# A change to a kernel

A Trainium2 kernel in raw Bass. Each change is traced through the code before it is run; then its result is given, and at the end why.

## The inputs

From the reference program:

~~~python
D_MODEL = 1024
BATCH = 1
SEQ = 256
DEPTH = 2
HEAD_DIM = 64
RMS_EPS = 1e-6
ROPE_THETA = 10000.0
Q_BLOCK = 128
N_BRANCHES = 3
BRANCH_WIDTH = 512
SSM_WIDTH = BRANCH_WIDTH
SSM_GROUP = 16
SSM_GROUPS = SSM_WIDTH // SSM_GROUP
SSM_STATE = 64
DT_MIN = 0.001
DT_MAX = 0.1
NSA_HEADS = 8
NSA_KV_HEADS = 2
NSA_GROUP = NSA_HEADS // NSA_KV_HEADS
NSA_WIDTH = NSA_HEADS * HEAD_DIM
NSA_KV_COLS = 3 * 2 * NSA_KV_HEADS * HEAD_DIM
NSA_GATE_COLS = 3 * NSA_HEADS
CMP_LEN = 32
CMP_STRIDE = 16
CMP_HIDDEN = 128
SEL_LEN = 64
SEL_TOPK = 16
WINDOW = 512
FORCE_BONUS = 1e6
SB_HEADS = 8
SB_WIDTH = SB_HEADS * HEAD_DIM
D_FF = 2816
CONV_WIDTH = 3
IN_WIDTH = SSM_WIDTH + NSA_WIDTH + NSA_KV_COLS + NSA_GATE_COLS + 3 * SB_WIDTH + N_BRANCHES * D_MODEL
kernel_name = "hybrid_s5_nsa_stickbreak_gated_merge"
~~~

The reference program's inputs, by name, type and shape:

~~~text
x: float32 [1, 256, 1024]
norm_mix: float32 [2, 1024]
w_in: float32 [2, 1024, 6424]
ssm_lam_re: float32 [2, 32, 64]
ssm_lam_im: float32 [2, 32, 64]
ssm_log_step: float32 [2, 32]
ssm_b_re: float32 [2, 32, 64, 16]
ssm_b_im: float32 [2, 32, 64, 16]
ssm_c_re: float32 [2, 32, 16, 64]
ssm_c_im: float32 [2, 32, 16, 64]
ssm_d: float32 [2, 32, 16]
ssm_w_glu: float32 [2, 512, 512]
cmp_w1_k: float32 [2, 32, 64, 128]
cmp_w2_k: float32 [2, 128, 64]
cmp_pos_k: float32 [2, 32, 64]
cmp_w1_v: float32 [2, 32, 64, 128]
cmp_w2_v: float32 [2, 128, 64]
cmp_pos_v: float32 [2, 32, 64]
w_branch: float32 [2, 3, 512, 1024]
w_out: float32 [2, 1024, 1024]
norm_ffn: float32 [2, 1024]
ffn_w_up: float32 [2, 1024, 5632]
ffn_conv_w: float32 [2, 3, 5632]
ffn_conv_b: float32 [2, 5632]
ffn_w_down: float32 [2, 2816, 1024]
norm_final: float32 [1024]
~~~

## The kernel

This version passes the check below. Parts that the changes do not touch are left out, as marked.

~~~python
from contextlib import ExitStack
import concourse.bass as bass
from concourse import mybir
F32 = mybir.dt.float32
F32R = mybir.dt.float32r
ALU = mybir.AluOpType
ACT = mybir.ActivationFunctionType
AX = mybir.AxisListType.X
P = 128
D = 1024
T = 256
DEPTH = 2
# ... lines 13 to 15 left out
HD = 64
SCALE = HD ** -0.5
HEADS = 8
CH = 512
JC = CH // P
# ... lines 21 to 25 left out
F = 2816
# ... lines 27 to 60 left out
BY_ROW = ({i for i, p in enumerate(PLAN) if p[0] in ("vg", "wide", "branch", "out")}
          | {C_FFN + 4 + 3 * c for c in range(STEPS - 1)} | {CHUNKS - 1})
PIECES = [(i, e) for i in range(CHUNKS) for e in range(2)]
PIECE_OF = {at: s for s, at in reversed(list(enumerate(PIECES)))}
# ... lines 65 to 71 left out
U_VG, U_K, U_Q, U_U, U_FILL = 0, 2, 4, 6, 8
# ... lines 73 to 76 left out
UNITS = U_FFN + 2 * STEPS
# ... lines 78 to 91 left out
SB_Z = {s: k for k, s in enumerate((25, 29, 34, 39))}
# ... lines 93 to 99 left out
S5_T = {s + 1: p for s, p in S5_X.items()}
S5_G = {s + 2 + e: 2 * p + e for s, p in S5_X.items() for e in range(2)}
S5_Y = {s + 5 + (p == 5): p // 2 for s, p in S5_X.items() if p % 2}
TABLE = {0: (4, 10, 5, 6), 1: (4, 10, 6, 7), 2: (10, ST, 5, 6), 3: (10, ST, 6, 7)}
# ... lines 104 to 118 stand in the diff
C_W2, C_B = 0, 44
def constants():
    import numpy as np
# ... lines 122 to 140 stand in the diff
        k[:, K_CMASK + 16 * t:K_CMASK + 16 * t + NC] = np.where(ends[None, :] <= i[:, None] + P * t, 0.0, NEG)
    for w in range(2):
        k[:, K_PAR + w] = ((i // GCH) % 2 == w)
        k[:, K_NPAR + w] = -k[:, K_PAR + w]
        k[:, K_HALF + w] = (i // STATES == w)
    k[i, K_SUM + i % 32] = 1.0
# ... lines 147 to 150 left out
    def __init__(self, sem, name, per_round, start=0, rounds=DEPTH):
        self.sem, self.name, self.per_round, self.start, self.made = sem, name, per_round, start, 0
        self.total = per_round * rounds
    def up(self, n=1):
        self.made += n
        return n
    def last(self):
        return self.start + self.made
    def at(self, r, k):
        return r * self.per_round + (self.start + k)
def build(nc, x, norm_mix, w_in, ssm_lam_re, ssm_lam_im, ssm_log_step, ssm_b_re, ssm_b_im,
# ... lines 162 to 164 left out
    with ExitStack() as ctx:
        def sb(name, shape, dtype=F32):
            return ctx.enter_context(nc.sbuf_tensor(name, shape, dtype))
# ... lines 168 to 170 left out
        def sem(name, per_round=0, start=0, rounds=DEPTH):
            t = Tally(ctx.enter_context(nc.semaphore(name)), name, per_round, start, rounds)
            tallies.append(t)
            return t
        ring = sb("ring", [P, RING, SLOT])
        kon = sb("kon", [P, K_ALL])
# ... lines 177 to 194 left out
        w2 = sb("w2", [P, 2, HD])
        uT = sb("uT", [P, JC, T])
        qr = sb("qr", [P, 4, T])
        kr = sb("kr", [P, 4, T])
# ... lines 199 to 204 left out
        vc = sb("vc", [P, 4, HD])
# ... lines 206 to 216 left out
        oN, oB, oS, yT = qr, sbk, sbq, uT
# ... lines 218 to 226 left out
        work = sb("work", [P, 3, 2, 2 * T])
        pr = work[:, 0:2]
        pT = work[:, 2]
        sbw = [work[:, e] for e in range(2)]
        sbp = kr[:, :, :].rearrange("p (h b) t -> p h (b t)", h=2)
# ... lines 232 to 235 left out
        ups = [kr[:, 2 * i:2 * i + 2, :] for i in range(2)]
        ones_row = kr[0:1, 0, 0:P]
        cv = work[:, 0]
        aT = work[:, 1]
# ... lines 240 to 246 stand in the diff
        bbt = s5h[:, 3, :, :].rearrange("p c (t i) -> p c t i", i=GCH)
        CN = cnat[:, :, :, :].rearrange("p c j q -> p (c j q)").rearrange("p (j q) -> p j q", j=JC)
        bx = gate[:, 0:4, :].rearrange("p a b -> p (a b)").rearrange("p (c t i) -> p c t i", c=2, t=ST)
        cx = gate[:, 4:8, :].rearrange("p a b -> p (a b)").rearrange("p (c j q) -> p c j q", c=2, j=JC)
# ... lines 251 to 259 left out
        pjs = [ctx.enter_context(nc.psum_tensor(f"pj{i}", [P, 2, 512], F32)) for i in range(2)]
        pj = [pjs[i][:, 0, :] for i in range(2)]
        bX = [bank(f"bX{i}") for i in range(2)]
        bY = pjs[1][:, 1, :]
        bA = bank("bA")
        bB = bank("bB")
        bO = pjs[0][:, 1, :]
        across_banks = [bX[0], bX[1], bA, bB]
# ... lines 268 to 272 left out
        consts_in = sem("consts_in")
# ... lines 274 to 279 left out
        pair_in = [sem(f"pair_in{i}", 16 * n) for i, n in enumerate(SIDES)]
# ... lines 281 to 296 left out
        unit_out = [sem(f"unit_out{i}", UNITS // 2, 1) for i in range(2)]
# ... lines 298 to 314 left out
        tab_ready = sem("tab_ready")
        bx_ready = sem("bx_ready", 2)
        cx_ready = sem("cx_ready", 2)
        bx_clear = sem("bx_clear")
# ... lines 319 to 325 stand in the diff
        hq_done = sem("hq_done", 2)
        hq_out = sem("hq_out", 2)
        hid_done = sem("hid_done", 2)
        hid_ready = sem("hid_ready", 2)
# ... lines 330 to 377 left out
        ident = kon[:, K_ID:K_ID + P]
        def chunk_at(l, i):
            return landed[i % RING].at(l, 16 * (i // RING + 1))
        def summed(n):
# ... lines 382 to 385 left out
            if U_K <= n < U_FILL + 4:
                return w_used, 2 * (n + 1)
            if n < U_K:
# ... lines 389 to 423 left out
            return slice(CH * h, CH * h + CH)
        def order(n, t, h):
            return 1 + (2 * h + t if n % 2 else 2 * t + h)
        def turned_bank(t, h):
# ... lines 428 to 433 stand in the diff
        def tiles_of(ap, l):
            return ap[:, ST * l:ST * l + ST]
        def w3(ap):
            return ap.rearrange("p (t o) -> p t o", o=1).broadcast_to([P, ST, GCH])
        block = ctx.enter_context(nc.Block())
        @block.sync
        def _(sp):
            sp.dma_start(xr[:, 0, :], xd[:, 0, :]).then_inc(x_in[0].sem, 16)
            sp.dma_start(kon[:, K_ID:K_ID + P], consts[:, K_ID:K_ID + P]).then_inc(ident_in.sem, 16)
# ... lines 443 to 460 left out
            def load(l, i):
# ... lines 462 to 469 left out
                elif kind == "vg":
                    dst = dst[:, 0:JC * VG].rearrange("p (k n) -> p k n", k=JC)
                    src = row(w_in, l)[:, CH * at[0]:CH * at[0] + CH, :].rearrange("l (k p) n -> p (l k) n", p=P)
                    for n, c in enumerate((C_KV + 384, C_KV + 640)):
# ... lines 474 to 487 left out
                else:
# ... lines 489 to 491 left out
                    if b == 1:
                        src = w.rearrange("l (s k p) n -> s p (l k) n", p=HD, s=2)
                        sp.dma_start(dst[0:HD], src[0]).then_inc(upper_in[h].sem, upper_in[h].up(16))
                        dst, src = dst[HD:P], src[1]
# ... lines 496 to 504 left out
            def load_ffn(l, i, part, c, turn=0, times=1):
# ... lines 506 to 512 left out
                else:
                    first = F if part == "value" else 0
                    src = row(ffn_w_up, l)[:, :, bass.ds(c * 256 + first, 256)].rearrange(
# ... lines 516 to 534 left out
            def load_mats(l):
                for r, w in enumerate((ssm_b_re, ssm_b_im)):
                    mat_in(bnat[:, r], row(w, l).rearrange("l (t w) p i -> (w p) (l t) i", w=2))
                for r, w in enumerate((ssm_c_re, ssm_c_im)):
                    mat_in(cnat[:, r], row(w, l).rearrange("l (j q) i p -> (q i) (l j) p", j=JC))
                for r, w in enumerate((cmp_w2_k, cmp_w2_v)):
                    mat_in(w2[:, r], row(w, l).rearrange("l e d -> (l e) d"))
            for l in range(DEPTH):
# ... lines 543 to 545 left out
                if l == 0:
                    sp.dma_start(kon[:, P:K_ALL], consts[:, P:K_ALL]).then_inc(consts_in.sem, 16)
# ... lines 548 to 554 left out
                for i in range(5, C_FFN):
# ... lines 556 to 562 left out
                    if i == I_Y + 4:
                        u = U_GLU - 1
                        sp.wait_ge(unit_out[u % 2].sem, unit_out[u % 2].at(l, u // 2 + 1))
                        sp.sem_inc(passed.sem, 1)
                        sp.dma_start(g_ffn, row(norm_ffn, l).broadcast_to([P, D]))\
                            .then_inc(g_in[0].sem, g_in[0].up(16))
                        after = norm_mix[l + 1:l + 2, :] if l < DEPTH - 1 else norm_final.rearrange("(o d) -> o d", o=1)
                        sp.dma_start(g_next, after.broadcast_to([P, D])).then_inc(g_in[1].sem, g_in[1].up(16))
# ... lines 571 to 585 left out
                with sp.Fori(0, LOOP) as j:
                    for e in range(2):
                        for n, part in enumerate(("gate", "value", "down")):
# ... lines 589 to 603 left out
        def _(pe):
            def mm(o, a, b, start, stop):
                return nc.tensor.matmul(o, a, b, start=start, stop=stop, skip_group_check=True)
            def tiles(n, lhs, rhs, kt, halves=(0, 1)):
                for m in halves:
                    for k in range(kt):
                        ins = mm(pj[n % 2][:, T * m:T * m + T], lhs(m, k), rhs(k), k == 0, k == kt - 1)
                if 1 in halves:
                    ins.then_inc(unit_done.sem, unit_done.up())
            def piece(l, s, o, turn=0):
                pe.wait_ge(w_lo.sem, w_lo.at(l, s + 1) + turn)
                hi, lo = (w[:, s % SPLIT, :].rearrange("p (k n) -> p k n", k=KD) for w in (wh, wl))
                for k in range(KD):
                    mm(o, hi[:, k, :], hh[:, k, :], k == 0, False)
                    mm(o, hi[:, k, :], hl[:, k, :], False, False)
                    ins = mm(o, lo[:, k, :], hh[:, k, :], False, k == KD - 1)
                return ins
            def across(l, s, t, o, first, n, start, stop):
                hi, lo = (w[:, s % SPLIT, 0:2 * n].rearrange("p (k n) -> p k n", k=2) for w in (wh, wl))
                c = slice(P * t, P * t + P)
                for k in range(2):
                    mm(o, hl[:, first + k, c], hi[:, k, :], start and k == 0, False)
                    mm(o, hh[:, first + k, c], lo[:, k, :], False, False)
                    ins = mm(o, hh[:, first + k, c], hi[:, k, :], False, stop and k == 1)
                return ins
            def wide(l, s, r, n, first, at=None):
                pe.wait_ge(w_lo.sem, w_lo.at(l, s + 1))
                for t in range(NT):
                    if r == 0:
                        pe.wait_ge(unit_out[t].sem, unit_out[t].at(l, n // 2))
                    if at:
                        pe.wait_ge(h_ready.sem, h_ready.at(l, at[t]))
                    ins = across(l, s, t, pj[t][:, :], first, CH, r == 0, r == 3)
# ... lines 637 to 639 left out
            def branch_rows(l, s, e, t, n, first):
                if t == 0:
                    pe.wait_ge(w_lo.sem, w_lo.at(l, s + 1))
                if e == 0:
                    pe.wait_ge(unit_out[t].sem, unit_out[t].at(l, n // 2))
                ins = across(l, s, t, pj[t][:, :], first + 2 * e, CH, e == 0, e == 1)
# ... lines 646 to 661 left out
            def idle(n, o=bY):
                for _ in range(n):
                    mm(o[:, 0:P], ident, ident, True, True)
            pe.wait_ge(ones_set.sem, 1)
            pe.wait_ge(g_row.sem, 16)
            for h in range(2):
                mm(first_gain[h], ones_row, g_next[0:1, half(h)], True, True).then_inc(g_spread.sem, 1)
            pe.wait_ge(ident_in.sem, 16)
            idle(4)
            for l in range(DEPTH):
                turn_normed(2 * l, 0)
                if l == 0:
                    pe.wait_ge(step_row.sem, 2)
                    nc.tensor.transpose(bO[:, 0:P], stP, ident).then_inc(lam_turned.sem, 1)
# ... lines 676 to 678 left out
                for t in range(NT):
                    pe.wait_ge(unit_out[t].sem, unit_out[t].at(l, 0))
# ... lines 681 to 694 left out
                    vg(s, 1)
                vg(3, 0)
                vg(3, 1)
                def narrow(n):
# ... lines 699 to 709 stand in the diff
                        pe.wait_ge(rows_in.sem, rows_in.at(l, 16 * 11))
                        for m, part in enumerate((stA, stB, stC)):
                            nc.tensor.transpose(bY[:, P * m:P * m + P], part, ident)\
                                .then_inc(par_turned.sem, par_turned.up())
                if l == 0:
# ... lines 715 to 725 stand in the diff
                    kind, *at = FILL[f]
                    n = U_FILL + f
                    if kind in ("sbv", "gate"):
                        r = 2 * (at[-1] % 2) + odd
                        wide(l, S_FILL + q, r, n - n % 2, 2 * r)
                    elif kind == "glu":
                        if odd == 0:
                            pe.wait_ge(unit_out[n % 2].sem, unit_out[n % 2].at(l, n // 2))
# ... lines 734 to 746 left out
                    else:
                        if odd == 0:
                            pe.wait_ge(unit_out[n % 2].sem, unit_out[n % 2].at(l, n // 2))
                        piece(l, S_FILL + q, pj[n % 2][:, T * odd:T * odd + T]).then_inc(w_used.sem, w_used.up())
                def cmp_hidden(r):
                    if r == 0:
                        pe.wait_ge(rot_ready.sem, rot_ready.at(l, 4))
# ... lines 754 to 756 left out
                    for a in range(L2):
                        c = 32 * (a % 4)
                        ins = nc.tensor.matmul((bA, bB)[r][c:c + 32, 0:P],
# ... lines 760 to 762 left out
                def cmp_sum(r):
                    pe.wait_ge(hq_out.sem, hq_out.at(l, r + 1))
                    mm((bA, bB)[r][:, P:P + 32], hp[:, r, :], kon[:, K_SUM:K_SUM + 32], True, True)\
                        .then_inc(hid_done.sem, hid_done.up())
                def cmp_out():
                    for r in range(2):
                        pe.wait_ge(hid_ready.sem, hid_ready.at(l, r + 1))
                        for s in range(2):
                            hs = hid[:, r, NC * s:NC * s + NC]
                            if r == 0:
                                ins = mm(bO[HD * s:HD * s + HD, 0:NC], w2[:, 0, :], hs, True, True)
                            else:
                                for t in range(NT):
                                    row = 32 * (2 * s + t)
                                    ins = nc.tensor.matmul(bB[row:row + NC, 64:64 + HD], hs, w2[:, 1, :], start=True,
                                                           stop=True, skip_group_check=True, tile_position=(0, row))
                        ins.then_inc(kc_done.sem, kc_done.up())
                def cmp_scores():
                    pe.wait_ge(kc_ready.sem, kc_ready.at(l, 1))
                    for i in range(4):
                        for t in range(NT):
                            c = 16 * (NT * i + t)
                            for s in range(2):
                                ins = mm((bA, bO)[s][:, c:c + NC], qr[HD * s:HD * s + HD, i, P * t:P * t + P],
                                         kc[HD * s:HD * s + HD, 0:NC], True, True)
                    ins.then_inc(cs_done.sem, cs_done.up())
                def cmp_turn():
                    pe.wait_ge(cp_ready.sem, cp_ready.at(l, 1))
                    for i in range(4):
                        ins = nc.tensor.transpose(bO[:, P * i:P * i + P],
                                                  cE[:, 4 * i:4 * i + 4, :].rearrange("p a b -> p (a b)"), ident)
                    ins.then_inc(pc_done.sem, pc_done.up())
                def s5_operands():
                    for r in range(2):
                        pe.wait_ge(bx_ready.sem, bx_ready.at(l, r + 1))
                        for j in range(JC):
                            ins = nc.tensor.transpose(bX[r][:, P * j:P * j + P],
                                                      bx[:, r, 4 * j:4 * j + 4, :].rearrange("p a b -> p (a b)"), ident)
                        ins.then_inc(bc_turned.sem, bc_turned.up())
                    for r in range(2):
# ... lines 803 to 805 left out
                        for j in range(JC):
                            ins = nc.tensor.transpose((bY, bX[0])[r][:, P * j:P * j + P], cx[:, r, j, :], ident)
                        ins.then_inc(bc_turned.sem, bc_turned.up())
                def nsa_scores(m):
# ... lines 810 to 815 left out
                    for s in range(2):
                        rows = slice(HD * s, HD * s + HD)
                        ins = mm((bA, bB)[s][:, 0:2 * w], qr[rows, i, P * t:P * t + P], kr[rows, 1:3, 0:w], True, True)
                    ins.then_inc(s_done.sem, s_done.up())
                def nsa_turn(r):
# ... lines 821 to 826 left out
                    for n in range(4):
                        s, c = (ROUNDS[r - 1] == m, n) if m % 2 else (n // 2, n % 2)
                        ins = nc.tensor.transpose(bO[:, P * n:P * n + P], pr[:, m % 2, int(s), P * c:P * c + P], ident)
# ... lines 830 to 836 left out
                def nsa_values(m):
# ... lines 838 to 840 left out
                    outs = [bY[HD * s:HD * s + HD, T + P * t:T + P * t + P] for s in range(2)]
                    for s in range(2):
                        mm(outs[s], vc[:, 2 * s + t, :], pcT[:, i, :], True, False)
                    for b in range(2):
                        for k in range(t + 1):
                            for s in range(2):
                                src = pT[:, s, P * (2 * b + k):P * (2 * b + k) + P] if t else \
                                    pT[:, 0, P * (2 * s + b):P * (2 * s + b) + P]
                                ins = mm(outs[s], vn[:, k, b, HD * s:HD * s + HD], src, False, b == 1 and k == t)
                    ins.then_inc(v_done.sem, v_done.up())
                    in_y["o"] += t
                def sb_scores(k):
                    if k == 0:
                        for f in (4, 5):
                            n = U_FILL + f
                            pe.wait_ge(unit_out[n % 2].sem, unit_out[n % 2].at(l, n // 2 + 1))
# ... lines 857 to 859 left out
                    for e in range(2):
                        rows = slice(HD * e, HD * e + HD)
                        mm((bA, bB)[e][:, 0:T], sbk[rows, k, 0:P], sbq[rows, k, :], True, False)
                    for e in range(2):
                        rows = slice(HD * e, HD * e + HD)
                        ins = mm((bA, bB)[e][:, T:T + P], sbk[rows, k, P:T], sbq[rows, k, P:T], False, False)
# ... lines 866 to 888 left out
                def s5_inputs(p):
                    if p == 0:
                        pe.wait_ge(unit_out[0].sem, unit_out[0].at(l, 4))
                        pe.wait_ge(unit_out[1].sem, unit_out[1].at(l, 4))
# ... lines 893 to 952 left out
                for h in range(2):
                    for r in range(4 - 2 * h):
                        first = 2 * r + JC if r < 2 else 2 * r - JC
                        wide(l, S_OUT + 4 * h + r, r, U_OUT + 2 * h, first,
# ... lines 957 to 973 left out
                def up(s, n, turn=0, times=1):
                    pe.wait_ge(unit_out[n % 2].sem, unit_out[n % 2].at(l, n // 2) + turn * 2)
                    for m in range(2):
                        pe.wait_ge(w_lo.sem, w_lo.at(l, s + m + 1) + turn * TURN)
                        hi, lo = (w[:, (s + m) % SPLIT, :].rearrange("p (k n) -> p k n", k=KD) for w in (wh, wl))
                        o = pjs[n % 2][:, m, :].rearrange("p (c t) -> p c t", c=2)
                        for k in range(KD):
                            if s + m == S_FFN and k % JC == 0:
                                pe.wait_ge(h_ready.sem, h_ready.at(l, 11 + k // JC))
                            mm(o, hi[:, k, :], h2[:, :, k, :], k == 0, False)
                        for k in range(KD):
                            ins = mm(o[:, 0, :], lo[:, k, :], hh[:, k, :], False, k == KD - 1)
                        ins.then_inc(w_used.sem, 1)
                        w_used.made += times
                def down(s, k, t, h, start, stop):
                    o, c = across_banks[2 * t + h][:, :], slice(T * k + P * t, T * k + P * t + P)
                    hi, lo = (w[:, (s + k) % SPLIT, half(h)] for w in (wh, wl))
                    mm(o, al[:, c], hi, start, False)
                    mm(o, ah[:, c], lo, False, False)
                    return mm(o, ah[:, c], hi, False, stop)
# ... lines 994 to 1016 left out
                pe.wait_ge(unit_out[0].sem, unit_out[0].at(l, n // 2 + 1))
                idle(6, bO)
# ... lines 1019 to 1032 left out
        def _(a):
# ... lines 1034 to 1049 left out
                A(turned(hh, t, k), turned_bank(t, h), ACT.Copy).then_inc(h_hi.sem, h_hi.up())
            def load_root():
                A(one[:, 0:1], one[:, 1:2], ACT.Sqrt)
            def copy_out(l, n, dst, func=ACT.Copy, scale=1.0):
                t, k = summed(n)
# ... lines 1055 to 1060 stand in the diff
                if kind_of(i) == "branch" and i < I_Y + 2:
                    a.wait_ge(upper_in[i - I_Y].sem, upper_in[i - I_Y].at(l, 16))
                if i < len(SIDES):
                    a.wait_ge(pair_in[i].sem, pair_in[i].at(l, 16 * SIDES[i]))
                a.wait_ge(w_used.sem, w_used.at(l, s + 1 - SPLIT) + turn * TURN)
# ... lines 1066 to 1068 left out
            def spread_c():
                a.wait_ge(mats_in.sem, mats_in.at(0, 16 * 6))
                a.wait_ge(consts_in.sem, 16)
                for c, mask in enumerate((K_PAR, K_NPAR)):
                    for w in range(2):
                        ins = A(cx[:, c, :, STATES * w:STATES * w + STATES], cnat[:, c], ACT.Copy,
                                scale=kon[:, mask + w:mask + w + 1])
                    ins.then_inc(cx_ready.sem, cx_ready.up())
            a.wait_ge(setup.sem, 5)
            for l in range(DEPTH):
# ... lines 1079 to 1099 left out
                if l == 0:
# ... lines 1101 to 1103 left out
                    A(lam, bO[:, 0:L_ST], ACT.Copy).then_inc(lam_ready.sem, 1)
                    A(of_layers(step), bO[:, L_ST:P].rearrange("p (l r) -> p l r", l=DEPTH)[:, :, 0:ST], ACT.Exp)\
# ... lines 1106 to 1110 left out
                if l == 0:
                    a.wait_ge(ang_ready.sem, 2)
                    A(sn, red, ACT.Sin)
                    A(sh, red, ACT.Sin, scale=0.5).then_inc(sin_ready.sem, 1)
                for t in range(NT):
# ... lines 1116 to 1118 left out
                    A(ng[:, t, :], pj[t][:, 2 * P:VG], ACT.Copy).then_inc(unit_out[t].sem, unit_out[t].up())
                    split_hi(l, 5 + t)
                for t in range(NT):
                    a.wait_ge(unit_out[t].sem, unit_out[t].at(l, 1))
                A(ng[:, :, :], ng[:, :, :], ACT.Tanh, scale=0.5).then_inc(ng_ready.sem, ng_ready.up())
                for n, dst in enumerate((kr[:, 0:2, :], kr[:, 2:4, :], qr[:, 0:2, :], qr[:, 2:4, :],
                                         uT[:, 0:2, :], uT[:, 2:4, :]), U_K):
                    split_hi(l, 2 * n + 3)
                    copy_out(l, n, dst)
# ... lines 1128 to 1133 stand in the diff
                            .then_inc(par_ready.sem, par_ready.up())
                def branch_hi(dst, src):
                    A(hh[:, dst, :], src, ACT.Copy).then_inc(b_hi.sem, b_hi.up())
                for q in range(SLOTS):
# ... lines 1138 to 1144 left out
                    if q in NSA_C:
# ... lines 1146 to 1150 left out
                        A(pT[:, r % 3 // 2, :], bO[:, :], ACT.Copy).then_inc(t_ready.sem, t_ready.up())
# ... lines 1152 to 1172 left out
                    if q in SB_M:
                        k = SB_M[q]
                        a.wait_ge(r_done.sem, r_done.at(l, k + 1))
                        for e in range(2):
                            ins = A(sbw[k % 2][:, e, 0:384], (bA, bB)[e][:, 0:384], ACT.Exp)
                        ins.then_inc(w_exp.sem, w_exp.up())
                    if q in SB_A:
# ... lines 1180 to 1186 left out
                        for e in range(2):
                            ins = A(w[:, e, :], (bA, bB)[e][:, 0:384], ACT.Abs)
# ... lines 1189 to 1224 left out
                    if q == CMP_HID:
                        for r in range(2):
                            a.wait_ge(hq_done.sem, hq_done.at(l, r + 1))
                            A(hp[:, r, :], (bA, bB)[r][:, 0:P], ACT.Copy).then_inc(hq_out.sem, hq_out.up())
                    if q == CMP_HID + 1:
                        for r in range(2):
                            a.wait_ge(hid_done.sem, hid_done.at(l, r + 1))
                            A(hid[:, r, 0:2 * NC].rearrange("p (g n) -> p g n", g=2),
                              (bA, bB)[r][:, P:P + 32].rearrange("p (g n) -> p g n", g=2)[:, :, 0:NC], ACT.Gelu_apprx_tanh)\
                                .then_inc(hid_ready.sem, hid_ready.up())
                    if q == CMP_OUT:
                        a.wait_ge(kc_done.sem, kc_done.at(l, 1))
                        A(kc[:, 0:NC], bO[:, 0:NC], ACT.Copy).then_inc(kc_ready.sem, kc_ready.up())
                        a.wait_ge(kc_done.sem, kc_done.at(l, 2))
                        for r in range(0, P, 32):
                            ins = A(vc[r:r + NC, r // 32, :], bB[r:r + NC, 64:64 + HD], ACT.Copy)
                        ins.then_inc(kc_ready.sem, kc_ready.up())
                    if q == CMP_S:
                        for n in range(4):
                            a.wait_ge(bc_turned.sem, bc_turned.at(l, n + 1))
                            src = (bX[0], bX[1], bY, bX[0])[n]
# ... lines 1246 to 1253 left out
                    if q == CMP_T + 1:
                        a.wait_ge(pc_done.sem, pc_done.at(l, 1))
                        A(pcT[:, :, :], bO[:, :].rearrange("p (i t) -> p i t", i=4), ACT.Copy)\
# ... lines 1257 to 1295 left out
                def ffn_step(c, cc, turn=0, times=1):
# ... lines 1297 to 1309 left out
                    a.wait_ge(unit_out[n % 2].sem, unit_out[n % 2].at(l, n // 2 + 1) + turn * 2)
# ... lines 1311 to 1336 left out
        def _(v):
# ... lines 1338 to 1347 left out
            v.sem_inc(unit_out[0].sem, 1)
            v.sem_inc(unit_out[1].sem, 1)
# ... lines 1350 to 1360 left out
            def norm_rows(n, t):
                v.wait_ge(root_ready.sem, root_ready.at(n, t + 1))
                nc.vector.reciprocal(rstd[:, t:t + 1], rstd[:, t:t + 1]).then_inc(dve_step.sem, dve_step.up())
                v.wait_ge(dve_step.sem, dve_step.last())
# ... lines 1365 to 1381 left out
            def x_out(l, t, h):
# ... lines 1383 to 1386 left out
                STT(xq, pj[t][:, :], 0.5, xq, ALU.mult, ALU.add).then_inc(unit_out[t].sem, unit_out[t].up())
                v.wait_ge(unit_out[t].sem, unit_out[t].at(l, n // 2 + 1))
# ... lines 1389 to 1391 left out
            def merge(l, n, b, q):
                u = gate_unit(b, q)
                v.wait_ge(unit_out[u % 2].sem, unit_out[u % 2].at(l, u // 2 + 1))
# ... lines 1395 to 1404 left out
                STT(dst, gates[:, b, t, half(h)], 1.0, pj[t][:, :], ALU.add, ALU.mult)\
                    .then_inc(unit_out[n % 2].sem, unit_out[n % 2].up())
            def stepped(ins):
                ins.then_inc(dve_step.sem, dve_step.up())
                v.wait_ge(dve_step.sem, dve_step.last())
# ... lines 1410 to 1422 left out
            def turns():
# ... lines 1424 to 1429 left out
                nc.vector.tensor_copy(tab[:, 1, :, 0], tiles_of(sn, 0))
                TT(ar, mag, cs, ALU.mult)
                TT(ai, mag, sn, ALU.mult)
# ... lines 1433 to 1446 left out
            def table(tmp, lo, hi, first, last):
                m = hi - lo
                tc, tn = tab[:, 0, lo:hi, :], tab[:, 1, lo:hi, :]
                for e in range(first, last):
                    n = 1 << e
                    both, turned_both = tab[:, 0:2, lo:hi, :], tmp[:, :, 0:m, 0:n]
                    cn = tab[:, 0:1, lo:hi, n - 1:n].broadcast_to([P, 2, m, n])
                    nn = tab[:, 1:2, lo:hi, n - 1:n].broadcast_to([P, 2, m, n])
# ... lines 1455 to 1458 left out
            def s5_b():
                v.wait_ge(mats_in.sem, mats_in.at(0, 16 * 6))
                f, g = w3(tiles_of(fr, 0)), w3(tiles_of(fi, 0))
                f, g = (e.rearrange("p (c t) i -> p c t i", c=1).broadcast_to([P, 2, ST, GCH]) for e in (f, g))
# ... lines 1463 to 1471 left out
            for l in range(DEPTH):
# ... lines 1473 to 1479 left out
                if l == 0:
                    v.wait_ge(lam_in.sem, 64)
                    for w in range(DEPTH):
                        rows = slice(L_ST + 32 * w, L_ST + 32 * w + ST)
                        nc.vector.tensor_copy(
                            stP[rows, :].rearrange("t (w p) -> t w p", w=2),
                            lstep[rows, :].rearrange("t (w o) -> t w o", o=1).broadcast_to([ST, 2, HD]))\
# ... lines 1487 to 1525 left out
                split_lo(l, 10)
                if l == 0:
                    s5_b()
                for s in range(11, 13):
# ... lines 1530 to 1544 stand in the diff
                    if n == 1:
                        split_lo(l, 14)
                    if n:
                        split_lo(l, 14 + n)
                v.wait_ge(rot_ready.sem, rot_ready.at(l, 4))
                v.wait_ge(unit_out[1].sem, unit_out[1].at(l, 2))
# ... lines 1551 to 1554 left out
                for c, (src, own, sw) in enumerate(((kr[:, 0, :], *k_pos), (kr[:, 3, :], *v_pos))):
                    rows = src.rearrange("p (m w) -> p m w", w=CSTR)
                    for g in range(2):
                        for w in range(2):
                            pos = (own if g == w else sw)[HD * g:HD * g + HD, :]
                            for b in range(2):
                                h8 = L2 // 2
                                ins = TT(blk[HD * w:HD * w + HD, c, g, 0:NC, h8 * b:h8 * b + h8],
                                         rows[HD * g:HD * g + HD, b:b + NC, w::2],
                                         pos[:, h8 * b:h8 * b + h8].rearrange("p (o a) -> p o a", o=1)
                                         .broadcast_to([HD, NC, h8]), ALU.add)
# ... lines 1566 to 1574 left out
                def cmp_softmax():
                    v.wait_ge(cs_done.sem, cs_done.at(l, 1))
                    def per_key(n):
                        return cm[:, n, :].rearrange("p (n o) -> p n o", o=1).broadcast_to([P, NSA, NC])
                    cmask = kon[:, K_CMASK:K_CMASK + 16 * NT].rearrange("p (o t c) -> p o t c", o=1, t=NT)
                    for s in range(2):
                        raw = (bA, bO)[s][:, 0:8 * NSA].rearrange("p (i t c) -> p i t c", i=4, c=16)
                        ins = TT(cS.rearrange("p (i s t) c -> p i s t c", i=4, s=2)[:, :, s, :, :],
                                 raw[:, :, :, 0:NC], cmask[:, :, :, 0:NC].broadcast_to([P, 4, NT, NC]), ALU.add)
                    ins.then_inc(dve_step.sem, dve_step.up())
                    v.wait_ge(dve_step.sem, dve_step.last())
                    nc.vector.tensor_reduce(cm[:, 0, :], cS, AX, ALU.max).then_inc(dve_step.sem, dve_step.up())
                    v.wait_ge(dve_step.sem, dve_step.last())
                    TS(cm[:, 0, :], cm[:, 0, :], 0.1 * NEG, None, ALU.max).then_inc(dve_step.sem, dve_step.up())
                    v.wait_ge(dve_step.sem, dve_step.last())
                    TT(cS, cS, per_key(0), ALU.subtract).then_inc(cs_ready.sem, cs_ready.up())
                    v.wait_ge(ce_ready.sem, ce_ready.at(l, 1))
                    nc.vector.tensor_reduce(cm[:, 1, :], cP, AX, ALU.add).then_inc(dve_step.sem, dve_step.up())
                    v.wait_ge(dve_step.sem, dve_step.last())
                    TS(cm[:, 1, :], cm[:, 1, :], 1e-30, None, ALU.max).then_inc(dve_step.sem, dve_step.up())
                    v.wait_ge(dve_step.sem, dve_step.last())
                    nc.vector.reciprocal(cm[:, 1, :], cm[:, 1, :]).then_inc(dve_step.sem, dve_step.up())
                    v.wait_ge(dve_step.sem, dve_step.last())
                    g0 = ng[:, :, :].rearrange("p t (s i b) -> p i s t b", s=2, b=3)
                    TT(cm[:, 2, :].rearrange("p (i s t) -> p i s t", i=4, s=2),
                       cm[:, 1, :].rearrange("p (i s t) -> p i s t", i=4, s=2), g0[:, :, :, :, 0], ALU.mult)\
                           .then_inc(dve_step.sem, dve_step.up())
                    v.wait_ge(dve_step.sem, dve_step.last())
                    TT(cP, cP, per_key(2), ALU.mult).then_inc(cp_ready.sem, cp_ready.up())
                def nsa_max(m):
# ... lines 1605 to 1609 left out
                    for s in range(2):
                        for b in range(2):
                            n = 2 * s + b
                            ins = nc.vector.tensor_tensor_reduce(
                                pr[:, m % 2, s, w * b:w * b + w], (bA, bB)[s][:, w * b:w * b + w],
                                kon[:, K_MASK + T - w:K_MASK + T], -SCALE, -3.0 * NEG, ALU.add, ALU.min,
# ... lines 1616 to 1628 left out
                def s5_turn(s):
# ... lines 1630 to 1632 left out
                    for c in range(2):
                        ins = TT(halves(s5as[s % 6][:, c, :]), halves(bX[s % 2][:, :]),
                                 tab[:, c, s:s + 1, :].broadcast_to([P, 4, P]), ALU.mult)
                    ins.then_inc(x5_used.sem, x5_used.up())
                def s5_scan(s):
                    v.wait_ge(x5_turned.sem, x5_turned.at(l, s + 1))
                    decay = tiles_of(mag, l)[:, s:s + 1].broadcast_to([P, P])
                    for b in range(2):
# ... lines 1641 to 1646 left out
                        ins.then_inc(dve_step.sem, dve_step.up())
                        v.wait_ge(dve_step.sem, dve_step.last())
# ... lines 1649 to 1652 left out
                def table_ends():
                    for n, (src, sign) in enumerate(((0, 1.0), (1, 1.0), (1, -1.0), (0, 1.0))):
# ... lines 1655 to 1659 left out
                for q in range(SLOTS):
# ... lines 1661 to 1666 left out
                    if q - 1 in SB_O:
                        k = SB_O[q - 1]
                        v.wait_ge(o_done.sem, o_done.at(l, k + 1))
                        nc.vector.tensor_copy(oB[:, k, :], bO[:, 0:T]).then_inc(ob_ready.sem, ob_ready.up())
                    if q in NSA_R:
                        nsa_sum(NSA_R[q])
                    if q in SB_P:
# ... lines 1674 to 1677 left out
                        for e in range(2):
                            ins = STT(sbp[:, e, 0:384], (bA, bB)[e][:, 0:384], 0.0, sbw[k % 2][:, e, 0:384], ALU.max, ALU.add)
# ... lines 1680 to 1704 left out
                    if q in OS_SPLIT:
                        n = OS_SPLIT[q]
                        u = U_GLU + n
                        v.wait_ge(unit_out[u % 2].sem, unit_out[u % 2].at(l, u // 2 + 1))
                        o = oS[:, 2 * n:2 * n + 2, :]
                        TS(o, o, 0.5, 0.5, ALU.mult, ALU.add).then_inc(dve_step.sem, dve_step.up())
                        v.wait_ge(dve_step.sem, dve_step.last())
# ... lines 1712 to 1749 left out
                def taps(n, e, tile, turn=0, times=1):
                    u = unit_out[n % 2]
# ... lines 1752 to 1764 left out
                def ffn_step(c, cc, turn=0, times=1):
# ... lines 1766 to 1775 left out
                    if cc == STEPS - 1:
                        n = U_FFN + 2 * cc + 1
                        v.wait_ge(sg_ready.sem, sg_ready.at(l, cc + 1))
                        v.wait_ge(unit_out[n % 2].sem, unit_out[n % 2].at(l, n // 2 + 1))
# ... lines 1780 to 1804 left out
        def _(g):
# ... lines 1806 to 1809 left out
            def spread_c(l):
                g.wait_ge(mats_in.sem, mats_in.at(l, 16 * 6))
                for c, mask in enumerate((K_PAR, K_NPAR)):
                    for w in range(2):
                        m = kon[:, mask + w:mask + w + 1].rearrange("p (a b) -> p a b", a=1)
                        ins = TT(cx[:, c, :, STATES * w:STATES * w + STATES], cnat[:, c],
                                 m.broadcast_to([P, JC, STATES]), ALU.mult)
                    ins.then_inc(cx_ready.sem, cx_ready.up())
            def spread_b(l):
# ... lines 1819 to 1826 left out
                for c in range(2):
                    for w in range(2):
                        m = kon[:, K_HALF + w:K_HALF + w + 1].rearrange("p (a b) -> p a b", a=1)
                        ins = TT(bx[:, c, :, GCH * w:GCH * w + GCH], bb[:, c], m.broadcast_to([P, ST, GCH]), ALU.mult)
                    ins.then_inc(bx_ready.sem, bx_ready.up())
            def table(l, lo, hi, first, last):
                m = hi - lo
                tc, tn = tab[:, 0, lo:hi, :], tab[:, 1, lo:hi, :]
                if first == 0:
                    nc.gpsimd.tensor_copy(tc[:, :, 0], tiles_of(cs, l)[:, lo:hi])
                    stepped(nc.gpsimd.tensor_copy(tn[:, :, 0], tiles_of(sn, l)[:, lo:hi]))
                for e in range(first, last):
                    n = 1 << e
                    u, w = (t[:, lo:hi, 0:n] for t in tmp_p)
                    cn = tc[:, :, n - 1:n].broadcast_to([P, m, n])
                    nn = tn[:, :, n - 1:n].broadcast_to([P, m, n])
# ... lines 1843 to 1846 left out
                    TT(tc[:, :, n:2 * n], tc[:, :, n:2 * n], u, ALU.subtract)
                    stepped(TT(tn[:, :, n:2 * n], tn[:, :, n:2 * n], w, ALU.add))
            for l in range(DEPTH):
                if l == 0:
# ... lines 1851 to 1857 stand in the diff
                    g.wait_ge(unit_out[n % 2].sem, unit_out[n % 2].at(l, n // 2 + 1))
                    if k >= 4:
                        g.wait_ge(m_ready.sem, m_ready.at(l, k - 3))
                    m = mr[:, k % 2, half(k % 4 // 2)]
# ... lines 1862 to 1871 left out
                def s5_back(s):
                    g.wait_ge(g5_ready.sem, g5_ready.at(l, s + 1))
                    gs = s5xs[s % 2].rearrange("p c (b t) -> p (c b) t", b=2)
                    for c in range(2):
                        ins = TT(s5as[s % 6][:, c, :].rearrange("p (m t) -> p m t", m=4), gs,
                                 tab[:, c, s:s + 1, :].broadcast_to([P, 4, P]), ALU.mult)
# ... lines 1878 to 1902 left out
                def product(cc, turn=0, times=1):
                    n = U_FFN + 2 * cc + 1
                    g.wait_ge(sg_ready.sem, sg_ready.at(l, cc + 1) + turn * 2)
                    g.wait_ge(unit_out[n % 2].sem, unit_out[n % 2].at(l, n // 2 + 1) + turn * 2)
# ... lines 1907 to 1930 left out
def kernel(**inputs):
    import numpy as np
# ... lines 1933 to 1940 left out
    for name in names + ["consts"]:
        a = constants() if name == "consts" else np.ascontiguousarray(inputs[name])
        arrays[f"in_{name}"] = a
        args.append(nc.dram_tensor(f"in_{name}", a.shape, mybir.dt.from_np(a.dtype), kind="ExternalInput").ap())
# ... lines 1945 to 1948 left out
~~~

## The check

Each version is built for the chip and then run in the instruction-level simulator with its race detector on. The run must end, and the outputs must be finite and agree with the reference within bounds. A version can fail by a data race, a semaphore race, a deadlock, NaN or inf, wrong values, a read of memory that it has not written, or a refusal by the build. The simulator fills memory that was never written with NaN and refuses most reads of bytes that still belong to an earlier tile.

## Change 1, to the kernel above

~~~diff
--- before.py
+++ after.py
@@ -104,15 +104,15 @@
 OS_SPLIT = {47: 0, 49: 1}
 GELU, ON_SPLIT, OB_SPLIT = 42, 34, 46
 SPLIT_AT = {q: S_FILL + 2 + q for q in range(1, 37)} | {(32 if j < 7 else 36) + 2 * j: S_Y + j for j in range(3, 10)}
-K_ID, K_ROT, K_TRI, K_NEG1 = 0, 128, 256, 384
-K_COS, K_SIN = 512, 768
-K_MASK = 1024
-K_CMASK = 1280
-K_PAR = 1312
-K_NPAR = 1314
-K_HALF = 1316
-K_SUM = 1318
-K_ALL = 1350
+K_ID, K_TRI, K_NEG1 = 0, 128, 256
+K_COS, K_SIN = 384, 640
+K_MASK = 896
+K_CMASK = 1152
+K_PAR = 1184
+K_NPAR = 1186
+K_HALF = 1188
+K_SUM = 1190
+K_ALL = 1222
 A_D, A_PK, A_PV, A_PKS = 16, 64, 80, 112
 L_RE, L_IM, L_ST = 0, 32, 64
 B_W0, B_W1, B_PVS = 0, 22 * 2, 96
@@ -122,19 +122,13 @@
     k = np.zeros((P, K_ALL), np.float32)
     i = np.arange(P)
     k[:, K_ID:K_ID + P] = np.eye(P)
-    for m in range(P):
-        d = m % HD
-        if d < HD // 2:
-            k[m + HD // 2, K_ROT + m] = -1.0
-        else:
-            k[m - HD // 2, K_ROT + m] = 1.0
     k[:, K_TRI:K_TRI + P] = -(i[:, None] >= i[None, :]).astype(np.float32)
     k[:, K_NEG1:K_NEG1 + P] = -1.0
     freq = (np.float32(1.0) / (np.float32(10000.0) ** (np.arange(0, HD, 2, dtype=np.float32) / np.float32(HD))))
     ang = np.arange(T, dtype=np.float32)[:, None] * freq[None, :].astype(np.float32)
     cs, sn = np.cos(ang).T, np.sin(ang).T
     k[:, K_COS:K_COS + T] = np.tile(cs, (4, 1))
-    k[:, K_SIN:K_SIN + T] = np.tile(sn, (4, 1))
+    k[:, K_SIN:K_SIN + T] = np.tile(np.concatenate([-sn, sn]), (2, 1))
     k[:, K_MASK + P:K_MASK + 2 * P] = np.where(i[None, :] <= i[:, None], 0.0, NEG)
     for t in range(NT):
         ends = np.arange(NC) * CSTR + CMP - 1
@@ -240,7 +234,7 @@
         yt = work[:, 2]
         cS = work[:, 2, 0, 0:NSA * NC].rearrange("p (n c) -> p n c", c=NC)
         cP = cE[:, :, 0:NC]
-        rt = work[:, 0, 0, :]
+        swapped = work[:, 1:3].rearrange("p n c t -> p (n c t)")
         blk = s5a[:, :, :].rearrange("p a b -> p (a b)").rearrange("p (r g n a) -> p r g n a", r=2, g=2, a=L2)
         hp = work[:, 1, 0, :].rearrange("p (r e) -> p r e", r=4)
         bb = s5h[:, 2, :, :].rearrange("p c (t i) -> p c t i", i=GCH)
@@ -319,7 +313,7 @@
         bc_turned = sem("bc_turned", 4)
         bc_ready = sem("bc_ready", 4)
         dve_step = sem("dve_step")
-        rot_done = sem("rot_done", 4)
+        rot_in = sem("rot_in", 64 * 4)
         rot_cos = sem("rot_cos", 4)
         rot_ready = sem("rot_ready", 4)
         blk_ready = sem("blk_ready", 2)
@@ -428,6 +422,8 @@
             return across_banks[2 * t + h][:, :].rearrange("p (k c) -> p k c", k=JC)
         def turned(buf, t, k):
             return buf[:, k:k + JC, P * t:P * t + P]
+        def rope_at(n):
+            return (0, 2 * T, 3 * T, 5 * T)[n - U_K], (2, 1, 2, 2)[n - U_K]
         def of_layers(ap):
             return ap.rearrange("p (l r) -> p l r", l=DEPTH)
         step, lrs, th, mag, sn, sh, kk, t1, red, cs, ar, ai, den, rden, nr, fr, fi, t2 = (s5p[:, n, :] for n in range(18))
@@ -699,11 +695,6 @@
                     pe.wait_ge(unit_out[n % 2].sem, unit_out[n % 2].at(l, n // 2))
                     for m in range(2):
                         piece(l, 2 * n + m, pj[n % 2][:, T * m:T * m + T]).then_inc(w_used.sem, w_used.up())
-                def rotate(o, src, u):
-                    pe.wait_ge(unit_out[u % 2].sem, unit_out[u % 2].at(l, u // 2 + 1))
-                    src = src.rearrange("p a b -> p (a b)")
-                    mm(o[:, 0:src.shape[1]], kon[:, K_ROT:K_ROT + P], src, True, True)\
-                        .then_inc(rot_done.sem, rot_done.up())
                 for n in range(U_K, U_U):
                     narrow(n)
                     if n == U_Q:
@@ -715,11 +706,7 @@
                     pe.wait_ge(consts_in.sem, 16)
                     pe.wait_ge(lam_ready.sem, 1)
                     pe.wait_ge(step_exp.sem, 1)
-                rotate(bO, kr[:, 0:2, :], U_K)
-                rotate(bX[1], kr[:, 2:3, :], U_K + 1)
                 narrow(U_U)
-                rotate(bA, qr[:, 0:2, :], U_Q)
-                rotate(bB, qr[:, 2:4, :], U_Q + 1)
                 narrow(U_U + 1)
                 def filler(q):
                     f, odd = q // 2, q % 2
@@ -1055,6 +1042,13 @@
                 a.wait_ge(t.sem, t.at(l, k))
                 src = unit(n) if len(dst.shape) == 3 else pj[n % 2][:, :]
                 A(dst, src, func, scale=scale).then_inc(unit_out[n % 2].sem, unit_out[n % 2].up())
+            def swap_halves(l, n, src):
+                a.wait_ge(unit_out[n % 2].sem, unit_out[n % 2].at(l, n // 2 + 1))
+                first, m = rope_at(n)
+                for r in range(0, P, 32):
+                    to = r ^ 32
+                    a.dma_start(swapped[to:to + 32, first:first + T * m].rearrange("p (m t) -> p m t", m=m),
+                                src[r:r + 32, 0:m, :]).then_inc(rot_in.sem, rot_in.up(16))
             def split_hi(l, s, turn=0, times=1):
                 i = PIECES[s][0]
                 a.wait_ge(landed[i % RING].sem, chunk_at(l, i) + turn * 32)
@@ -1128,6 +1122,8 @@
                     if l == 0 and n == U_K + 1:
                         spread_c()
                     split_hi(l, 2 * n + 4)
+                    if n < U_U:
+                        swap_halves(l, n, dst)
                     if n == U_Q:
                         a.wait_ge(par_turned.sem, par_turned.at(l, 3))
                         A(par[:, :, :], bY[:, 0:3 * P].rearrange("p (n c) -> p n c", n=3), ACT.Copy)\
@@ -1530,15 +1526,11 @@
                     split_lo(l, s)
                 split_lo(l, 13)
                 sin_b = kon[:, K_SIN:K_SIN + T].rearrange("p (o t) -> p o t", o=1)
-                for n, (o, dst) in enumerate(((bO, kr[:, 0:2, :]), (bX[1], kr[:, 2:3, :]),
-                                              (bA, qr[:, 0:2, :]), (bB, qr[:, 2:4, :]))):
-                    v.wait_ge(rot_done.sem, rot_done.at(l, n + 1))
-                    if n:
-                        v.wait_ge(rot_ready.sem, rot_ready.at(l, n))
-                    m = dst.shape[1]
-                    r2 = rt[:, 0:T * m].rearrange("p (m t) -> p m t", m=m)
-                    TT(r2, o[:, 0:T * m].rearrange("p (m t) -> p m t", m=m), sin_b.broadcast_to([P, m, T]), ALU.mult)\
-                        .then_inc(dve_step.sem, dve_step.up())
+                for n, dst in enumerate((kr[:, 0:2, :], kr[:, 2:3, :], qr[:, 0:2, :], qr[:, 2:4, :])):
+                    v.wait_ge(rot_in.sem, rot_in.at(l, 64 * n + 64))
+                    first, m = rope_at(U_K + n)
+                    r2 = swapped[:, first:first + T * m].rearrange("p (m t) -> p m t", m=m)
+                    TT(r2, r2, sin_b.broadcast_to([P, m, T]), ALU.mult).then_inc(dve_step.sem, dve_step.up())
                     v.wait_ge(dve_step.sem, dve_step.last())
                     v.wait_ge(rot_cos.sem, rot_cos.at(l, n + 1))
                     TT(dst, dst, r2, ALU.add).then_inc(rot_ready.sem, rot_ready.up())
@@ -1851,7 +1843,7 @@
                     nc.gpsimd.memset(bx, 0.0).then_inc(bx_clear.sem, bx_clear.up())
                 cos_b = kon[:, K_COS:K_COS + T].rearrange("p (o t) -> p o t", o=1)
                 for n, dst in enumerate((kr[:, 0:2, :], kr[:, 2:3, :], qr[:, 0:2, :], qr[:, 2:4, :])):
-                    g.wait_ge(rot_done.sem, rot_done.at(l, n + 1))
+                    g.wait_ge(rot_in.sem, rot_in.at(l, 64 * n + 64))
                     TT(dst, dst, cos_b.broadcast_to([P, dst.shape[1], T]), ALU.mult)\
                         .then_inc(rot_cos.sem, rot_cos.up())
                 def add_merged(k, n):
~~~

### Trace

1. Hunks in order.
- Constants: `K_ROT` goes and every later offset drops by 128, so `K_ALL` is 1222.
- `constants()`: the rotation matrix goes. `K_SIN` becomes `[-sn, sn]` tiled twice.
- Views: `rt` (`work[:, 0, 0, :]`) goes. `swapped` is `work[:, 1:3]`, flat.
- Semaphores: `rot_done` (4 per round) becomes `rot_in` (256 per round).
- Helper `rope_at(n)` returns an offset and a count.
- PE: `rotate` and its four calls go, with use of bO, bX[1], bA and bB there.
- ACT: new `swap_halves`, four DMAs per unit, called for n = 2..5.
- DVE: waits `rot_in`, multiplies in place in `swapped`, then adds into `dst`.
- GpSimd: waits `rot_in` in place of `rot_done`.

2. Does the constant layout hold? The starts are 0, 128, 256, 384, 640, 896, 1152, 1184, 1186, 1188 and 1190. `K_COS` and `K_SIN` are 256 wide, the mask 256, cmask 32, three pairs of 2, and the sum 32, ending at 1222. There is no overlap. The load `kon[:, P:K_ALL]` follows the new names, and `K_TRI` now sits at P, so it is loaded too.

3. Is the arithmetic the same rotation? The old matrix gave out[m] = -src[m+32] for d < 32 and +src[m-32] otherwise. The loop has r = 0, 32, 64, 96 and `to = r ^ 32` = 32, 0, 96, 64, so `swapped[m]` is src[m^32]. The sine has 32 frequencies; `np.concatenate([-sn, sn])` is 64 rows, tiled to 128, negative for d < 32. The signs agree.

4. Do the four regions of `swapped` fit? `work[:, 1:3]` has 2·2·512 = 2048 elements per partition. `rope_at` gives 2:(0,2), 3:(512,1), 4:(768,2), 5:(1280,2), hence [0,512), [512,768), [768,1280), [1280,1792). They are disjoint and inside. For n = 3 the DMA reads `src[r:r+32, 0:1, :]`, that is `kr[:, 2:3]`, leaving the value row `kr[:, 3]` alone. Partitions stay in dim 0 on both sides, so the DMA form is legal, and it is SBUF to SBUF.

5. Other users of those bytes: `aT`, `pT`, `yt`, `cS` and `hp` are views of them. `hp` is written by ACT at `q == CMP_HID`, after `cmp_hidden(0)` waits `rot_ready.at(l, 4)`, which follows the last DVE read of `swapped`. In layer 1 the old `aT` readers lead into the residual, the norm and the new unit's matmul, whose result ACT waited for. Whether scratch views in the omitted lines overlap cannot be told.

6. Does the DMA read `dst` after ACT has written it? `swap_halves` waits `unit_out[n % 2].at(l, n // 2 + 1)`. For n = 2, layer 0, with start 1, that is 1 + 2 = 3: the initial 1, unit 0, unit 2. The increment rides on the ACT copy itself in `copy_out`, so the copy has completed.

7. Counts on `rot_in`: 4 DMAs × 16 = 64 per unit, 256 per layer, against `per_round` 256. DVE and GpSimd wait for 64, 128, 192 and 256. The totals match, so no wait starves.

8. Can `rot_in ≥ 64` be met by anything other than the four DMAs of unit 2? ACT runs n = 2: `copy_out`, `split_hi`, `swap_halves` (four DMAs). Then n = 3: `split_hi(l, 2 * n + 3)`, `copy_out`, at l = 0 `spread_c`, `split_hi(l, 2 * n + 4)`, `swap_halves` (four more). The waits printed in between are on `landed`, `w_used`, the summed tally, `unit_out`, `mats_in` and `consts_in`. None is on `rot_in` or on any reader of it. PE's `narrow(3)` needs `unit_out[1]` and weights, and not `rot_cos` or `rot_ready`.
So nothing holds unit 3's DMAs until unit 2's have landed. Each DMA raises the semaphore in parts as its engines finish, and the Trainium skill's DMA page states that a wait on a semaphore shared by two DMAs in flight can pass early, filled by the later one's completions. Same queue does not help, since completion is not FIFO.

9. Numbers for it. A 32-partition copy whose slowest dim is 32 on both sides uses k = 16. Three DMAs of unit 2 complete and the fourth stands at 10: 48 + 10 = 58. Six early increments of a unit 3 DMA bring 64. GpSimd's `g.wait_ge(rot_in.sem, rot_in.at(l, 64 * n + 64))` then passes and `TT(dst, dst, cos_b...)` overwrites `kr[:, 0:2]` while the fourth DMA is still reading it. DVE can read unwritten bytes of `swapped`. The same holds at 128 and 192 for units 3/4 and 4/5. Only 256 counts all of the layer's DMAs.

10. Does the surrounding code share a semaphore this way elsewhere? `mats_in` is waited at 16·6, the whole set of its six loads. `rows_in` at 16·11 likewise appears as one total. `upper_in[h]`, `g_in[0]`/`g_in[1]` and `landed[i % RING]` are split per slot. `rot_in` has intermediate thresholds with several DMAs outstanding, which none of those printed lines closes.

11. Which waits went with `rotate`? At l = 0 PE waited `consts_in.sem, 16` before the first rotation, so `rot_done` also told GpSimd that `kon` had landed. Now the first swap is issued on ACT at n = 2, while `spread_c`, with its `consts_in` wait, runs at n = 3 after `copy_out`. The printed GpSimd lines for layer 0 do a `memset(bx...)` and then the loop reading `K_COS`; no `consts_in` wait is among them. Lines 1806 to 1809 are left out and could hold one, so this is a second suspicion: an unordered read of `kon` against its load. DVE's first `K_SIN` read follows `s5_b`, part of which is also left out, so it stays undecided.

12. Deadlock? ACT blocks only on its own finished copy, PE no longer depends on rotation before `narrow(U_U)`, and the consumers wait for reachable totals. No cycle appears. The DVE in-place multiply, SBUF inputs at partition 0, and the add into `dst` after `rot_cos` are ordered through `dve_step` and `rot_cos`. PSUM loses accesses only.

13. Weighing. The arithmetic, spaces and totals hold. The certain fault is the shared `rot_in`: at threshold 64, increments from unit 3's DMAs are not ordered against the wait, so different increments can meet it. That wait stands before both the in-place multiply on `kr` and the doubtful `kon` read, so it is met first. The data races on `kr`, `swapped` and possibly `kon` rank behind it. The forecast is a semaphore race on `rot_in`, with a reported data race as the next likeliest form.

Verdict before the run: it fails with a semaphore race (chance of passing: 6 in 100).

### Result

The version failed with a semaphore race.

~~~text
SemaphoreRace: Activation (I-5408) increments semaphore 165:rot_in from 64 to 80 and is not ordered after Pool (I-9319)'s wait for it >= 64, which can be met by Activation (I-5387) (incremented it to 16), Activation (I-5388) (incremented it to 32), Activation (I-5389) (incremented it to 48), Activation (I-5390) (incremented it to 64) and also by Activation (I-5388) (incremented it to 32), Activation (I-5389) (incremented it to 48), Activation (I-5390) (incremented it to 64) and this update: on hardware the wait may pass after either.
~~~

## Trying a fix

Step 8 found it: Pool (I-9319) waits for 64, the sum of I-5387 to I-5390, while unit 3's I-5408 lifts `rot_in` from 64 to 80 unordered. Each unit needs its own semaphore. Step 11's lost `consts_in` order is restored before Pool's cosine and DVE's sine reads too.

~~~diff
--- before.py
+++ after.py
@@ -314,5 +314,5 @@
         bc_ready = sem("bc_ready", 4)
         dve_step = sem("dve_step")
-        rot_in = sem("rot_in", 64 * 4)
+        rot_in = [sem(f"rot_in{n}", 64) for n in range(4)]
         rot_cos = sem("rot_cos", 4)
         rot_ready = sem("rot_ready", 4)
@@ -1046,8 +1046,9 @@
                 a.wait_ge(unit_out[n % 2].sem, unit_out[n % 2].at(l, n // 2 + 1))
                 first, m = rope_at(n)
+                arrived = rot_in[n - U_K]
                 for r in range(0, P, 32):
                     to = r ^ 32
                     a.dma_start(swapped[to:to + 32, first:first + T * m].rearrange("p (m t) -> p m t", m=m),
-                                src[r:r + 32, 0:m, :]).then_inc(rot_in.sem, rot_in.up(16))
+                                src[r:r + 32, 0:m, :]).then_inc(arrived.sem, arrived.up(16))
             def split_hi(l, s, turn=0, times=1):
                 i = PIECES[s][0]
@@ -1526,7 +1527,9 @@
                     split_lo(l, s)
                 split_lo(l, 13)
+                if l == 0:
+                    v.wait_ge(consts_in.sem, 16)
                 sin_b = kon[:, K_SIN:K_SIN + T].rearrange("p (o t) -> p o t", o=1)
                 for n, dst in enumerate((kr[:, 0:2, :], kr[:, 2:3, :], qr[:, 0:2, :], qr[:, 2:4, :])):
-                    v.wait_ge(rot_in.sem, rot_in.at(l, 64 * n + 64))
+                    v.wait_ge(rot_in[n].sem, rot_in[n].at(l, 64))
                     first, m = rope_at(U_K + n)
                     r2 = swapped[:, first:first + T * m].rearrange("p (m t) -> p m t", m=m)
@@ -1842,7 +1845,9 @@
                 if l == 0:
                     nc.gpsimd.memset(bx, 0.0).then_inc(bx_clear.sem, bx_clear.up())
+                if l == 0:
+                    g.wait_ge(consts_in.sem, 16)
                 cos_b = kon[:, K_COS:K_COS + T].rearrange("p (o t) -> p o t", o=1)
                 for n, dst in enumerate((kr[:, 0:2, :], kr[:, 2:3, :], qr[:, 0:2, :], qr[:, 2:4, :])):
-                    g.wait_ge(rot_in.sem, rot_in.at(l, 64 * n + 64))
+                    g.wait_ge(rot_in[n].sem, rot_in[n].at(l, 64))
                     TT(dst, dst, cos_b.broadcast_to([P, dst.shape[1], T]), ALU.mult)\
                         .then_inc(rot_cos.sem, rot_cos.up())
~~~

Each of the four semaphores gets exactly 64 per layer, so a wait needs all four DMAs of its own unit. Layer 1's increments follow layer 0's consumers through the residual path. The two added waits are met by one early load and cannot form a cycle. Three more semaphores likely fit. The remaining risk is an unprinted user of `work[:, 1:3]` that races with the swap DMAs. Chance of passing: 77 in 100.

The patched version passed the check.

The run confirms that one semaphore per unit clears the race with all four DMAs per unit kept; it was simulated, not run on a chip. That cures the fault and gives up no printed overlap. The `consts_in` waits were never tested alone. The try's "lost `consts_in` order" states as fact what step 11 left a suspicion for Pool and undecided for the DVE, since neighbouring lines are left out, and "through the residual path" rests partly on left-out lines.

## Why change 1 failed

The rule that decides is in the message and on the DMA page of the Trainium skill: where an increment that a wait does not count is ordered neither after the wait nor after the increments that it counts, the threshold can be reached with that increment and does not say that the counted DMAs have landed. Unit 3's DMAs are issued with neither order against the wait for 64. Before the change, `rot_done` rose by one with each PE matmul, and those complete in program order.

A chip would be harmed too: Pool's `TT(dst, dst, cos_b...)` could overwrite `kr` while a DMA reads it, and the DVE could read bytes of `swapped` that have not landed.

The trace in hindsight. The forecast before the run was right. Steps 8 and 9 decided it and hold: 48 + 10 + 6 = 64, and k = 16 for 32 partitions.

Step 8's list of waits leaves out `pair_in` and `upper_in`, whose guards rest on left-out lines such as those of `SIDES` and `kind_of`; neither wait is on `rot_in`. Step 5 rests on left-out lines for layer 1, and its list of views leaves out `pr` and `sbw[1]`, which also cover `work[:, 1]`. The patched version passed, so no overlap of `swapped` with another user was reported.

Step 11's second suspicion, `kon` read before its load is ordered, was not reported by the failing run. The patched version has `consts_in` waits before the rotation's first `K_SIN` and `K_COS` reads, so those reads are ordered there. Whether the failing version lacked that order stays open.

To carry over. When a change replaces per-step compute increments with DMAs that share one semaphore, check for every intermediate threshold whether a later DMA can be issued both before that wait passes and before the DMAs that it counts have landed. If it can, order the later DMA after one of the two, or give each waited group its own semaphore. When a removed block held a wait, check that its other readers still have that order.
